# A change to a kernel

A Trainium2 kernel in raw Bass. Each change is traced through the code before it is run; then its result is given, and at the end why.

## The inputs

From the reference program:

~~~python
D_MODEL = 2048
BATCH = 1
SEQ = 256
DEPTH = 1
HEAD_DIM = 128
N_MIX_HEADS = D_MODEL // HEAD_DIM
NSA_HEADS = N_MIX_HEADS // 2
NSA_KV_GROUPS = 2
NSA_HPG = NSA_HEADS // NSA_KV_GROUPS
NSA_CMP_STRIDE = 16
NSA_CMP_LEN = 2 * NSA_CMP_STRIDE
NSA_SEL_BLOCK = 64
NSA_TOPN = 16
NSA_WINDOW = 512
NSA_FORCE_BONUS = 1.0e4
MOBA_HEADS = N_MIX_HEADS - NSA_HEADS
MOBA_BLOCK = 256
MOBA_TOPK = 3
Q_BLK = 64
MEM_LEN = 256
XA_HEADS = 4
XA_DIM = 128
PEER_HEADS = 8
PEER_NKEYS = 128
PEER_NEXPERTS = PEER_NKEYS * PEER_NKEYS
PEER_QDIM = 256
PEER_TOPK = 16
PEER_TOK_BLK = 128
DN_ALPHA = (2 * DEPTH) ** 0.25
DN_BETA = (8 * DEPTH) ** -0.25
LN_EPS = 1e-5
NSA_Q_COLS = NSA_HEADS * HEAD_DIM
NSA_KV_COLS = NSA_KV_GROUPS * HEAD_DIM
NSA_GATE_COLS = NSA_HEADS * 3
MOBA_COLS = MOBA_HEADS * HEAD_DIM
IN_SPLITS = [NSA_Q_COLS] + [NSA_KV_COLS] * 6 + [NSA_GATE_COLS] + [MOBA_COLS] * 3
IN_COLS = sum(IN_SPLITS)
kernel_name = 'nsa_moba_peer_deepnorm_hybrid'
def setup_inputs(seed: int = 0) -> dict:
    key = jax.random.key(seed)
    ks = jax.random.split(key, 24)
    nrm = lambda k, shape, s: jax.random.normal(k, shape, jnp.float32) * s
    L = DEPTH
    return {
        'x': nrm(ks[0], (BATCH, SEQ, D_MODEL), 1.0),
        'mem': nrm(ks[1], (BATCH, MEM_LEN, D_MODEL), 1.0),
        'w_in': nrm(ks[2], (L, D_MODEL, IN_COLS), D_MODEL ** -0.5),
        'cmp_pe_k': nrm(ks[3], (L, NSA_CMP_LEN, HEAD_DIM), 0.1),
        'cmp_w1_k': nrm(ks[4], (L, NSA_CMP_LEN, HEAD_DIM, HEAD_DIM), (NSA_CMP_LEN * HEAD_DIM) ** -0.5),
        'cmp_w2_k': nrm(ks[5], (L, HEAD_DIM, HEAD_DIM), HEAD_DIM ** -0.5),
        'cmp_pe_v': nrm(ks[6], (L, NSA_CMP_LEN, HEAD_DIM), 0.1),
        'cmp_w1_v': nrm(ks[7], (L, NSA_CMP_LEN, HEAD_DIM, HEAD_DIM), (NSA_CMP_LEN * HEAD_DIM) ** -0.5),
        'cmp_w2_v': nrm(ks[8], (L, HEAD_DIM, HEAD_DIM), HEAD_DIM ** -0.5),
        'w_out': nrm(ks[9], (L, NSA_Q_COLS + MOBA_COLS, D_MODEL), DN_BETA * (NSA_Q_COLS + MOBA_COLS) ** -0.5),
        'ln1_g': 1.0 + nrm(ks[10], (L, D_MODEL), 0.01),
        'ln1_b': nrm(ks[11], (L, D_MODEL), 0.01),
        'xa_wq': nrm(ks[12], (L, D_MODEL, XA_HEADS * XA_DIM), D_MODEL ** -0.5),
        'xa_wkv': nrm(ks[13], (L, D_MODEL, 2 * XA_HEADS * XA_DIM), D_MODEL ** -0.5),
        'xa_wo': nrm(ks[14], (L, XA_HEADS * XA_DIM, D_MODEL), DN_BETA * (XA_HEADS * XA_DIM) ** -0.5),
        'ln2_g': 1.0 + nrm(ks[15], (L, D_MODEL), 0.01),
        'ln2_b': nrm(ks[16], (L, D_MODEL), 0.01),
        'peer_wq': nrm(ks[17], (L, D_MODEL, PEER_HEADS * PEER_QDIM), D_MODEL ** -0.5),
        'peer_subkeys': nrm(ks[18], (L, PEER_HEADS, 2, PEER_NKEYS, PEER_QDIM // 2), (PEER_QDIM // 2) ** -0.5),
        'peer_u': nrm(ks[19], (L, PEER_NEXPERTS, D_MODEL), D_MODEL ** -0.5),
        'peer_v': nrm(ks[20], (L, PEER_NEXPERTS, D_MODEL), DN_BETA),
        'ln3_g': 1.0 + nrm(ks[21], (L, D_MODEL), 0.01),
        'ln3_b': nrm(ks[22], (L, D_MODEL), 0.01),
    }
def setup_inputs(seed=0):
    import zlib
    import numpy as np
    out = dict(_drawn_inputs(seed))
    spreads = {}
    factors = {'cmp_pe_k': 7.832, 'ln3_g': 5.529, 'ln3_b': 5.651}
    for name, (base, spread) in spreads.items():
        noise = np.random.default_rng([zlib.crc32(name.encode()), seed]).standard_normal(out[name].shape)
        drawn = base * np.exp(spread * noise) if base else spread * noise
        out[name] = __import__('jax').numpy.asarray(drawn.astype(out[name].dtype))
    for name, factor in factors.items():
        out[name] = (out[name] * factor).astype(out[name].dtype)
    return out
~~~

## The kernel

This version passes the check below. Parts that the changes do not touch are left out, as marked.

~~~python
from contextlib import ExitStack
import concourse.bass as bass
from concourse import mybir
F32 = mybir.dt.float32
F32R = mybir.dt.float32r
U32 = mybir.dt.uint32
ALU = mybir.AluOpType
ACT = mybir.ActivationFunctionType
AX_X = mybir.AxisListType.X
P = 128
T = 256
TT = T // P
D = 2048
KO = D // P
NQ = D // 512
HD = 128
NSA_H, MOBA_H, GROUPS = 8, 8, 2
CMP_STRIDE, CMP_LEN = 16, 32
N_CMP = T // CMP_STRIDE - 1
XA_H = 4
PEER_H, NKEYS, TOPK = 8, 128, 16
SCALE = float(HD) ** -0.5
ALPHA = 2.0 ** 0.25
EPS = 1e-5
# ... lines 25 to 38 left out
S_XO = 77
S_PQ = 81
# ... lines 41 to 49 left out
R = 4
AHEAD = R - 1
RP = 8
RV = 4
RH = 3
ND = 192
# ... lines 56 to 59 left out
N_NQ, N_GATE, N_MQK, N_XK, N_XQ, N_PQ, N_U = 8, 16, 17, 33, 37, 41, 57
B_KS, B_KW, B_NQ, B_MQ = 0, 2, 4, 12
# ... lines 62 to 65 left out
A_XO = A_H1 + XA_H
A_H2 = A_XO + 8
UNITS = 24
DEEP = 3
# ... lines 70 to 79 left out
class Steps:
    def __init__(self, eng, sem):
        self.eng, self.sem, self.n = eng, sem, 0
    def done(self, ins):
        ins.then_inc(self.sem, 1)
        self.n += 1
    def settle(self):
        self.eng.wait_ge(self.sem, self.n)
def build(nc, a):
    with ExitStack() as ctx:
        def sb(name, shape, dt=F32, c=ctx):
            return c.enter_context(nc.sbuf_tensor(name, shape, dt))
        def sem(name):
            return ctx.enter_context(nc.semaphore(name))
        bank = [ctx.enter_context(nc.psum_tensor(f"bank{i}", [P, 512], F32)) for i in range(8)]
        with ExitStack() as c0:
# ... lines 96 to 98 left out
            actT_hi = sb("actT_hi", [P, KO, T], F32R, c0)
            actT_lo = sb("actT_lo", [P, KO, T], F32R, c0)
# ... lines 101 to 109 left out
        ident = sb("ident", [P, P])
        stats = sb("stats", [P, TT, NQ, 6])
        mv2 = sb("mv2", [P, TT, 2])
        rstd = sb("rstd", [P, TT])
# ... lines 114 to 125 left out
        hres = sb("hres", [P, TT, D])
# ... lines 127 to 151 left out
        with ExitStack() as c1:
            gb = sb("gb", [P, 2, D], c=c1)
# ... lines 154 to 166 left out
        h2T = sb("h2T", [P, KO, ND])
# ... lines 168 to 218 left out
        landed = [sem(f"landed{r}") for r in range(R)]
        hi_ready = sem("hi_ready")
        lo_ready = sem("lo_ready")
        slots_done = sem("slots_done")
# ... lines 223 to 230 left out
        dve_nb = sem("dve_nb")
# ... lines 232 to 235 left out
        gb_landed = sem("gb_landed")
        subk_landed = sem("subk_landed")
        act_hi = sem("act_hi")
        act_lo = sem("act_lo")
        pool_step = sem("pool_step")
        consts = sem("consts")
        dve_step = sem("dve_step")
# ... lines 243 to 267 left out
        pv_done = sem("pv_done")
        var_ready = sem("var_ready")
        rstd_ready = sem("rstd_ready")
        ln_ready = sem("ln_ready")
        ht_done = sem("ht_done")
        xs_ready = sem("xs_ready")
        xm_ready = sem("xm_ready")
        xe_done = sem("xe_done")
        xp_ready = sem("xp_ready")
# ... lines 277 to 282 stand in the diff
        te_done = sem("te_done")
        pick_ready = sem("pick_ready")
        idx_psum = sem("idx_psum")
        idx_out = sem("idx_out")
        oh1_ready = sem("oh1_ready")
        oh2_ready = sem("oh2_ready")
        g_mm = sem("g_mm")
        g_out = sem("g_out")
        stage_out = [sem(f"stage_out{i}") for i in range(2)]
# ... lines 292 to 304 left out
        h2_ready = sem("h2_ready")
# ... lines 306 to 318 left out
        def _(sp):
# ... lines 320 to 324 left out
            with sp.Fori(0, rounds) as i:
                for r in range(R):
                    sp.wait_ge(lo_ready, i * R + (r + 1))
                    sp.dma_start(ring_raw[:, r, :], a["stream"][i * R + (R + r)]).then_inc(landed[r], 16)
            for s in range(R + rounds * R, S_U0):
                sp.wait_ge(lo_ready, s - R + 1)
                sp.dma_start(ring_raw[:, s % R, :], a["stream"][s]).then_inc(landed[s % R], 16)
            sp.wait_ge(lo_ready, S_U0)
            for x in range(RP):
                if x == R:
                    sp.wait_ge(slots_done, S_U0)
# ... lines 336 to 352 left out
            for j in range(NQ):
                sp.wait_ge(ln_ready, 16 + 2 * (j + 1))
                cols = slice(j * 512, (j + 1) * 512)
                sp.dma_start(a["out"].rearrange("(t p) d -> p t d", p=P)[:, :, cols], hres[:, :, cols]).then_inc(stored, 16)
            sp.wait_ge(stored, 16 * NQ)
        @block.gpsimd
        def _(pool):
# ... lines 360 to 377 left out
            for h in range(NSA_H):
                pool.tensor_scalar(distc[:, :, h, :], distc[:, :, h, :], SLOPES[2 * h], None, ALU.mult).then_inc(consts, 1)
            pool.wait_ge(act_lo, A_X)
            pool.dma_start(pe_raw[:], a["peT"]).then_inc(const_landed, 16)
            pool.dma_start(w2[:], a["w2"]).then_inc(const_landed, 16)
            for u in range(UNITS):
                pool.wait_ge(r_ready, u + 1)
                for t, (c0, c1) in enumerate(((0, P), (P, 384))):
                    pool.tensor_scalar(z[:, u % DEEP, c0:c1], z[:, u % DEEP, c0:c1], rr[:, u % DEEP, t:t + 1], None,
                                       ALU.mult).then_inc(p_ready, 1)
            pool.wait_ge(act_lo, A_MIX)
            pool.dma_start(hres[:], a["x"]).then_inc(res_landed, 16)
            pool.dma_start(mem_raw[:], a["memT"]).then_inc(mem_landed, 16)
            for k in range(2):
                if k:
                    pool.wait_ge(ln_ready, 8)
                for j, name in enumerate((f"ln{k + 1}_g", f"ln{k + 1}_b")):
                    pool.dma_start(gb[:, j, :], a[name].partition_broadcast(P)).then_inc(gb_landed, 16)
            pool.wait_ge(ln_ready, 16)
            pool.dma_start(subk[:], a["subkT"]).then_inc(subk_landed, 16)
            pool.iota(iota_row[:], [[1, P]], base=0, channel_multiplier=0, allow_small_or_imprecise_dtypes=True).then_inc(consts, 1)
            pool.wait_ge(slots_done, S_U0)
            for half in range(2):
                pool.dma_start(hrow[half * NS:(half + 1) * NS, :], hres[NS:P, 1, :]).then_inc(hrow_landed, 16)
# ... lines 402 to 419 left out
            for j, name in enumerate(("ln3_g", "ln3_b")):
                pool.dma_start(gb3[:, j, :], a[name].partition_broadcast(P)).then_inc(gb_landed, 16)
        @block.tensor
        def _(pe):
            PASSES = ((0, 0), (0, 1), (1, 0))
            ring = (ring_hi, ring_lo)
            act = (actT_hi, actT_lo)
            def block_slot(s, n, lap=None, fresh=None, tiles=(0, KO)):
                if tiles[0] == 0:
                    pe.wait_ge(lo_ready, s + 1 if lap is None else lap + (s + 1))
                for k in range(*tiles):
                    if fresh and k % 4 == 0:
                        pe.wait_ge(act_lo, fresh[k // 4])
                    for i, (w, x) in enumerate(PASSES):
                        last = pe.matmul(bank[n % 2][:, 0:T], ring[w][:, s % R, k * P:(k + 1) * P], act[x][:, k, :],
                                         start=(k == 0 and i == 0), stop=(k == KO - 1 and i == 2))
                if tiles[1] == KO:
                    last.then_inc(slots_done, 1)
            def row_slot(s, q, nq, outs, fresh=None):
                r = s % R
                pe.wait_ge(lo_ready, s + 1)
                if fresh:
                    pe.wait_ge(act_lo, fresh)
                for t in range(TT):
                    for j in range(4):
                        k = 4 * q + j
                        for n, (x, w) in enumerate(PASSES):
                            last = pe.matmul(outs[t][:, :], act[x][:, k, t * P:(t + 1) * P],
                                             ring[w][:, r, j * 512:(j + 1) * 512],
                                             start=(q == 0 and j == 0 and n == 0),
                                             stop=(q == nq - 1 and j == 3 and n == 2))
                last.then_inc(slots_done, 1)
            def pair(m):
                return bank[2 + 2 * (m % 2)], bank[3 + 2 * (m % 2)]
# ... lines 454 to 457 left out
            def compress(kv):
                out = bank[6 + kv]
                pe.wait_ge(blocks_lo, kv + 1)
                for half in range(2):
                    s = (S_W1K, S_W1V)[kv] + half
                    pe.wait_ge(lo_ready, s + 1)
                    for j in range(16):
# ... lines 465 to 468 left out
                        last = pe.matmul(out[:, 0:32], w[1], blocks_hl[:, l, 0, :], start=False, stop=(l == CMP_LEN - 1),
                                         skip_group_check=True)
                    last.then_inc(slots_done, 1)
# ... lines 472 to 485 left out
            for t in range(TT):
                last = pe.transpose(bank[7][:, t * P:(t + 1) * P], gateT[:, t * P:(t + 1) * P], ident[:])
            last.then_inc(gate_psum, 1)
            pe.wait_ge(kc_ready, 1)
            for t in range(TT):
                for h in range(NSA_H):
                    g = h // (NSA_H // GROUPS)
                    c = (t * NSA_H + h) * 16
                    last = pe.matmul(bank[6][:, c:c + 16], qkT[:, B_NQ + h, t * P:(t + 1) * P], kcT[:, 16 * g:16 * g + 16],
                                     start=True, stop=True)
            last.then_inc(sc_psum, 1)
# ... lines 497 to 503 left out
            for h in range(NSA_H):
                last = pe.matmul(bank[4 + h // 4][:, (h % 4) * P:(h % 4 + 1) * P], hid_m[:, h, :], w2[:, 1, :],
                                 start=True, stop=True)
                if h % 4 == 3:
                    last.then_inc(vc_psum, 1)
            pe.wait_ge(pc_ready, 1)
            for t in range(TT):
                last = pe.transpose(bank[7][:, t * P:(t + 1) * P], pc[:, t].rearrange("p h n -> p (h n)"), ident[:])
            last.then_inc(pct_psum, 1)
# ... lines 513 to 518 left out
            def turn(u):
# ... lines 520 to 522 left out
                for i in range(3):
                    last = pe.transpose(bank[6 + u % 2][:, i * P:(i + 1) * P], z[:, u % DEEP, i * P:(i + 1) * P], ident[:])
                last.then_inc(pt_done, 1)
# ... lines 526 to 567 left out
            for j in range(NQ):
                if j >= 2:
                    pe.wait_ge(dve_nb, 2 * (j - 1))
# ... lines 571 to 575 left out
            pe.wait_ge(dve_nb, 6)
            def turn_residual(kq, banks, ready):
                pe.wait_ge(ln_ready, ready)
                for t in range(TT):
                    for i in range(4):
                        k = 4 * kq + i
                        last = pe.transpose(bank[banks[t]][:, i * P:(i + 1) * P], hres[:, t, k * P:(k + 1) * P], ident[:])
                    last.then_inc(ht_done, 1)
            for q in range(4):
                row_slot(S_XV + q, q, 4, pair(7))
                if q == 0:
                    pe.wait_ge(dve_nb, 8)
                if q >= 2:
                    pe.wait_ge(act_lo, A_MEM + 2 * (q - 1))
                turn_residual(q, HT_BANKS[q % 2], 2 * (q + 1))
            for b in range(XA_H):
                pe.wait_ge(tb_out, N_XQ + b - 1)
                block_slot(S_XQ + b, N_XQ + b, fresh=[A_MEM + 2 * (q + 1) for q in range(4)] if b == 0 else None)
            pe.wait_ge(tb_out, N_PQ)
            pe.wait_ge(act_nb, 8)
            for h in range(XA_H):
                for t in range(TT):
                    last = pe.matmul(bank[2 + h][:, t * T:(t + 1) * T], xq[:, h, t * P:(t + 1) * P], xk[:, h, :],
                                     start=True, stop=True)
                last.then_inc(xs_ready, 1)
            for h in range(XA_H):
# ... lines 602 to 604 left out
                for kb in range(2):
                    for t in range(TT):
                        c = kb * T + t * P
                        last = pe.transpose(bank[6 + h % 2][:, c:c + P], xp[:, h, t * T + kb * P:t * T + kb * P + P], ident[:])
                last.then_inc(xt_done, 1)
                pe.wait_ge(xt_out, h + 1)
                if h >= 2:
                    pe.wait_ge(act_lo, A_H1 + h - 1)
                for kb in range(2):
                    last = pe.matmul(bank[h % 2][:, 0:T], xv[:, kb, h * HD:(h + 1) * HD], xpT[:, h % 2, kb * T:(kb + 1) * T],
# ... lines 615 to 632 stand in the diff
            for t in range(TT):
                for b in range(16):
                    last = pe.matmul(bank[4 * t + b // 4][:, (b % 4) * P:(b % 4 + 1) * P], pq[:, b, t * P:(t + 1) * P],
                                     subk[:, b, :], start=True, stop=True)
                last.then_inc(key_psum, 1)
            pe.wait_ge(key_out, 4)
            pe.wait_ge(h2_ready, 8)
            def early_slot(k, tiles=(0, KO)):
                if tiles[0] == 0:
                    pe.wait_ge(tb_out, N_U + k - 1)
                    pe.wait_ge(x_part[k % RP], 16 * (k // RP + 1))
                for ko in range(*tiles):
                    last = pe.matmul(bank[(N_U + k) % 2][:, 0:ND], experts[:, k % RP, ko * P:(ko + 1) * P], h2T[:, ko, :],
                                     start=(ko == 0), stop=(ko == KO - 1))
                if tiles[1] == KO:
                    last.then_inc(u_done, 1)
            for k in range(CHOICE_S - 1):
                early_slot(k)
            for t in range(TT):
                pe.wait_ge(pick_ready, t + 1)
                for c in range(3):
                    last = pe.transpose(bank[2 + t][:, c * P:(c + 1) * P], pick[:, t, c].rearrange("p h k -> p (h k)"), ident[:])
                last.then_inc(idx_psum, 1)
            early_slot(CHOICE_S - 1)
            for n in range(QUADS):
# ... lines 658 to 661 left out
                for j in range(QUAD):
                    last = pe.matmul(bank[4 + n % 4][:, j * P:(j + 1) * P], oh2[:, n % 2, j, :], oh1[:, n % 2, j, :],
                                     start=True, stop=True)
                last.then_inc(g_mm, 1)
# ... lines 666 to 676 left out
            for c in range(N_EARLY):
# ... lines 678 to 681 left out
                for j in V0_LAST if final else V0_FIRST:
# ... lines 683 to 687 left out
                    last = split_products(c % 8, hi[:, cols], lo[:, cols], [bank[b] for b in V0_BANKS[j]], c == 0, final)
                    if final and j != V0_LAST[-1]:
                        last.then_inc(v_bank, 1)
                last.then_inc(v_used, 1)
            def folded(j):
                pe.wait_ge(v_out, 4 + 2 * (NQ * (LATE_G - 1) + j + 1))
                if j >= 2:
                    pe.wait_ge(dve_nb, 16 + j - 1)
# ... lines 696 to 698 left out
            for g in range(LATE_G):
                for i in range(8):
# ... lines 701 to 708 left out
                    for ko in range(KO):
                        last = pe.matmul(bank[(N_U + c) % 2][:, 0:ND], tile[:, ko * P:(ko + 1) * P], h2T[:, ko, :],
                                         start=(ko == 0), stop=(ko == KO - 1))
                    last.then_inc(u_done, 1)
                if g == 0:
                    pe.wait_ge(c_out, NQ)
                for j in range(NQ):
                    pe.wait_ge(v_out, 4 + max(0, 2 * (NQ * g + j - 1)))
                    for half in range(2):
# ... lines 718 to 720 left out
                        for c4 in range(4):
# ... lines 722 to 724 left out
                            cols = slice(c4 * 512, (c4 + 1) * 512)
                            last = split_products(c, hi[:, cols], lo[:, cols], pair(j), c == 0, c == 7)
                        last.then_inc(v_used, 1)
# ... lines 728 to 731 left out
            folded(NQ - 1)
        @block.scalar
        def _(act):
            st = Steps(act, act_step)
            def high(s, lap=None):
                r, laps = s % R, 16 * (s // R + 1)
                act.wait_ge(landed[r], laps if lap is None else lap * (16 // R) + laps)
                if lap is not None:
                    act.wait_ge(slots_done, lap + (s - AHEAD))
# ... lines 741 to 749 stand in the diff
                    act.copy(dst(t), bank[2 + 2 * (m % 2) + t][:, :]).then_inc(act_nb, 1)
            def block_out(s, n, dst, scale=None, lap=None):
                act.wait_ge(slots_done, s + 1 if lap is None else lap + (s + 1))
                if scale is None:
                    ins = act.copy(dst, bank[n % 2][:, 0:T])
                else:
                    ins = act.mul(dst, bank[n % 2][:, 0:T], scale)
                ins.then_inc(tb_out, 1)
            for k in range(4):
                q = slice(4 * k, 4 * k + 4)
                act.wait_ge(x_landed[k], 16)
                act.copy(actT_hi[:, q, :], act_raw[:, q, :]).then_inc(act_hi, 1)
                if k < AHEAD:
                    high(k)
            for n in range(8):
                high(n + AHEAD)
                if n == 0:
                    act.wait_ge(act_lo, A_X)
                block_out(n, n, cmpT[:, n, 0:T] if n < 4 else qkT[:, n - 4, :])
            def blocks_high(kv):
                act.wait_ge(blocks_ready, kv + 1)
                act.copy(blocks_hl[:, :, 0, :], blocks[:]).then_inc(blocks_hi, 1)
            def hidden(kv):
                act.wait_ge(slots_done, (S_W1K, S_W1V)[kv] + 2)
                act.copy(hpart[:, kv, :], bank[6 + kv][:, 32:64]).then_inc(hid_part, 1)
# ... lines 775 to 777 left out
            for s in range(S_W1K, S_NQ):
                high(s + AHEAD)
            hidden(0)
            blocks_high(1)
            for b in range(NSA_H):
                high(S_NQ + b + AHEAD)
                block_out(S_NQ + b, N_NQ + b, qkT[:, B_NQ + b, :], SCALE)
            act.wait_ge(kc_psum, 1)
            act.copy(kcT[:], bank[6][:, 128:160]).then_inc(kc_ready, 1)
# ... lines 787 to 804 left out
            for b in range(2):
                act.wait_ge(vc_psum, b + 1)
                act.copy(vcm[:, 4 * b:4 * b + 4, :].rearrange("p h d -> p (h d)"), bank[4 + b][:, :]).then_inc(vc_ready, 1)
            act.wait_ge(pct_psum, 1)
            act.copy(pcT[:], bank[7][:, 0:T]).then_inc(pct_ready, 1)
# ... lines 810 to 815 left out
            def turned_out(u):
# ... lines 817 to 819 left out
                act.copy(pT[:, u % 2, :], bank[6 + u % 2][:, 0:384]).then_inc(pt_out, 1)
            def out_of_bank(u):
                h, i, kind = units[u][2], u // 3, u % 3
                if kind:
                    act.wait_ge(pv_done, u + 1)
                    act.copy(heads[:, h, :], bank[3 if kind == 2 else 2][:, 0:T]).then_inc(head_out, 1)
# ... lines 826 to 843 left out
            act.wait_ge(slots_done, S_WOUT)
            for k in range(4):
                q = slice(4 * k, 4 * k + 4)
                act.wait_ge(head_out, 16)
                act.copy(actT_hi[:, q, :], heads[:, q, :]).then_inc(act_hi, 1)
            for s in range(S_WOUT, S_XK):
                high(s + AHEAD)
                if s >= S_XK - 4:
                    k = s - (S_XK - 4)
                    q = slice(4 * k, 4 * k + 4)
                    act.wait_ge(mem_landed, 16)
                    act.wait_ge(slots_done, s + 1)
                    act.copy(actT_hi[:, q, :], mem_raw[:, q, :]).then_inc(act_hi, 1)
            high(S_XK + AHEAD)
            deviation(1)
            for b in range(XA_H):
                if b:
                    high(S_XK + b + AHEAD)
                block_out(S_XK + b, N_XK + b, xk[:, b, :])
            def residual_high(kq, first):
                for t in range(TT):
                    act.wait_ge(ht_done, first + 2 * kq + t + 1)
                    act.copy(actT_hi[:, 4 * kq:4 * kq + 4, t * P:(t + 1) * P],
                             bank[HT_BANKS[kq % 2][t]][:].rearrange("p (k t) -> p k t", k=4)).then_inc(act_hi, 1)
            for q in range(4):
                high(S_XV + q + AHEAD)
                act.wait_ge(slots_done, S_XV + q + 1)
                residual_high(q, 0)
            rows_out(S_XV + 3, 7, lambda t: xv[:, t, :])
            for b in range(XA_H):
                high(S_XQ + b + AHEAD)
                block_out(S_XQ + b, N_XQ + b, xq[:, b, :])
            for h in range(XA_H):
                act.wait_ge(xm_ready, h + 1)
                for t in range(TT):
                    act.activation(xp[:, h, t * T:(t + 1) * T], bank[2 + h][:, t * T:(t + 1) * T], ACT.Exp,
                                   bias=xm[:, h, t:t + 1], scale=SCALE, accum_out=xr[:, h, t:t + 1]).then_inc(xe_done, 1)
            for h in range(XA_H):
                act.wait_ge(xt_done, h + 1)
                if h >= 2:
                    act.wait_ge(xo_done, h - 1)
# ... lines 885 to 900 stand in the diff
                block_out(S_PQ + b, N_PQ + b, pq[:, b, :])
            act.wait_ge(key_psum, 1)
            for i in range(4):
                act.copy(sc[:, 4 * i:4 * i + 4, :].rearrange("p b k -> p (b k)"), bank[i][:, :]).then_inc(key_out, 1)
            def early_activation(k):
                act.wait_ge(u_done, k + 1)
                act.activation(early_chunk(k), bank[(N_U + k) % 2][:, 0:ND], ACT.Gelu_apprx_tanh).then_inc(tb_out, 1)
            for k in range(CHOICE_S):
                early_activation(k)
# ... lines 910 to 913 left out
                if k == CHOICE_S - 2:
                    for t in range(TT):
                        act.wait_ge(idx_psum, t + 1)
                        act.copy(idxT[:, :, t * P:(t + 1) * P],
                                 bank[2 + t][:, 0:384].rearrange("p (c t) -> p c t", c=3)).then_inc(idx_out, 1)
            for n in range(QUADS):
# ... lines 920 to 924 left out
                act.copy(stage[:, b, :, q4 * QUAD:(q4 + 1) * QUAD],
# ... lines 926 to 935 left out
            def v_high(m):
# ... lines 937 to 942 left out
                act.copy(v_split(m)[0], tile).then_inc(v_hi, 1)
            def w_high(c):
# ... lines 945 to 947 left out
                act.copy(w_split[:, c % 8, 0:ND], wt[:, c % 2, :]).then_inc(w_hi, 1)
# ... lines 949 to 967 left out
            for n, j in enumerate(V0_LAST):
                if n < NQ - 1:
# ... lines 970 to 972 left out
                act.copy(accC[:, j * 512:(j + 1) * 512], bank[V0_BANKS[j][1]][:, :]).then_inc(c_out, 1)
            for g in range(EARLY_G, GROUPS_P):
                for i in range(8):
# ... lines 976 to 978 left out
                    act.activation(ga[:, i % 2, :], bank[(N_U + i) % 2][:, 0:ND], ACT.Gelu_apprx_tanh).then_inc(tb_out, 1)
                    if i:
                        w_high(c - 1)
                    if 3 <= i < 3 + RH:
                        v_high(8 * g + i - 3)
                w_high(8 * g + 7)
                for i in range(8):
                    if i + RH < 8:
                        v_high(8 * g + i + RH)
# ... lines 988 to 994 stand in the diff
            def low(s, lap=None):
                r = s % R
                dve.wait_ge(hi_ready, s + 1 if lap is None else lap + (s + 1))
                dve.tensor_tensor(ring_lo[:, r, :], ring_raw[:, r, :], ring_hi[:, r, :].bitcast(F32),
                                  ALU.subtract).then_inc(lo_ready, 1)
            def part(ap, src):
                return dve.tensor_tensor(ap[1], src, ap[0].bitcast(F32), ALU.subtract)
            for k in range(4):
                q = slice(4 * k, 4 * k + 4)
                dve.wait_ge(act_hi, k + 1)
                part((actT_hi[:, q, :], actT_lo[:, q, :]), act_raw[:, q, :]).then_inc(act_lo, 1)
                if k < AHEAD:
                    low(k)
            dve.wait_ge(act_lo, A_X)
            st.done(dve.memset(cmpT[:, :, T:], 0.0))
            for s in range(4):
                low(s + AHEAD)
            def blocks_sum(kv):
                dve.wait_ge(const_landed, 32)
                for g in range(GROUPS):
                    src = cmpT[:, 2 * kv + g, 0:CW]
                    windows = bass.AP(src.tensor, src.offset, [src.ap[0], [1, CMP_LEN], [CMP_STRIDE, 16]])
                    ins = dve.tensor_tensor(blocks[:, :, 16 * g:16 * g + 16], windows,
                                            pe_raw[:, kv, :].unsqueeze(2).broadcast_to([P, CMP_LEN, 16]), ALU.add)
                    st.done(ins)
                st.settle()
                dve.sem_inc(blocks_ready, 1)
            def blocks_low(kv):
                dve.wait_ge(blocks_hi, kv + 1)
                part((blocks_hl[:, :, 0, :], blocks_hl[:, :, 1, :]), blocks[:]).then_inc(blocks_lo, 1)
            def hidden_sum(kv):
                dve.wait_ge(hid_part, kv + 1)
                dve.tensor_tensor(hpart[:, kv, :], hpart[:, kv, :], bank[6 + kv][:, 0:32], ALU.add).then_inc(hid_sum, 1)
# ... lines 1028 to 1067 left out
            dve.tensor_tensor(thn(zc), thn(zc), wide(mc), ALU.subtract).then_inc(zc_ready, 1)
# ... lines 1069 to 1086 left out
            def biased(u):
# ... lines 1088 to 1092 left out
                dve.scalar_tensor_tensor(out=z[:, u % DEEP, :], in0=dist[:], scalar=slope, in1=bank[4 + u % 2][:, 0:384],
                                         op0=ALU.mult, op1=ALU.add).then_inc(z_done, 1)
# ... lines 1095 to 1110 left out
            def moba_blocks(upto):
                nonlocal done
                while done < min(upto, 2 * MOBA_H):
                    low(S_MQK + done + AHEAD)
# ... lines 1115 to 1125 left out
            def add_rows(s, bank0, j, scale, nb, stat):
                for t in range(TT):
                    h = hres[:, t, j * 512:(j + 1) * 512]
                    dve.scalar_tensor_tensor(out=h, in0=h, scalar=scale, in1=bank[bank0 + t][:, :], op0=ALU.mult,
                                             op1=ALU.add).then_inc(dve_nb, 1)
                if stat:
                    dve.wait_ge(dve_nb, nb)
                    for t in range(TT):
                        st.done(dve.bn_stats(stats[:, t, j, :], hres[:, t, j * 512:(j + 1) * 512]))
            def norm(gains, n, meanwhile=()):
                spare = list(meanwhile)
                st.settle()
                for t in range(TT):
                    st.done(dve.bn_aggr(mv2[:, t, :], stats[:, t].rearrange("p j c -> p (j c)")))
                st.settle()
                st.done(dve.tensor_scalar(rstd[:], mv2[:, :, 1], EPS, None, ALU.add))
                st.settle()
                dve.reciprocal(rstd[:], rstd[:]).then_inc(var_ready, 1)
# ... lines 1144 to 1152 stand in the diff
                        for t in range(TT):
                            st.done(dve.scalar_tensor_tensor(out=hres[:, t, c], in0=hres[:, t, c], scalar=mv2[:, t, 0:1],
                                                             in1=gains[:, 0, c], op0=ALU.subtract, op1=ALU.mult))
                    if j:
                        c = slice((j - 1) * 512, j * 512)
                        dve.wait_ge(dve_step, marked)
                        for t in range(TT):
                            dve.scalar_tensor_tensor(out=hres[:, t, c], in0=hres[:, t, c], scalar=rstd[:, t:t + 1],
                                                     in1=gains[:, 1, c], op0=ALU.mult, op1=ALU.add).then_inc(ln_ready, 1)
                    if spare and j == 2:
                        spare.pop(0)()
            def add_folded(j):
                h = hres[:, 1, j * 512:(j + 1) * 512]
                dve.wait_ge(back_ready, j + 1)
                dve.scalar_tensor_tensor(out=h, in0=h, scalar=ALPHA, in1=bank[6 + j % 2][:, :], op0=ALU.mult,
                                         op1=ALU.add).then_inc(dve_nb, 1)
                dve.wait_ge(dve_nb, 16 + j + 1)
                st.done(dve.bn_stats(stats[:, 1, j, :], h))
# ... lines 1171 to 1178 stand in the diff
            for k in range(4):
                q = slice(4 * k, 4 * k + 4)
                dve.wait_ge(act_hi, A_X + k + 1)
                part((actT_hi[:, q, :], actT_lo[:, q, :]), heads[:, q, :]).then_inc(act_lo, 1)
            for j in range(NQ):
                for q in range(4):
                    s = S_WOUT + 4 * j + q
                    low(s + AHEAD)
                    if j == NQ - 1:
                        k = slice(4 * q, 4 * q + 4)
                        dve.wait_ge(act_hi, A_MIX + q + 1)
                        part((actT_hi[:, k, :], actT_lo[:, k, :]), mem_raw[:, k, :]).then_inc(act_lo, 1)
                dve.wait_ge(slots_done, s + 1)
                dve.wait_ge(res_landed, 16)
                add_rows(s, 2 + 2 * ((3 + j) % 2), j, ALPHA, 2 * (j + 1), True)
            norm(gb, 1, [lambda: low(S_XK + AHEAD), lambda: low(S_XK + 1 + AHEAD)])
            for s in range(S_XK + 2, S_XV):
                low(s + AHEAD)
            for q in range(4):
                low(S_XV + q + AHEAD)
                residual_low(q, A_MEM)
            for s in range(S_XQ, S_XO):
                low(s + AHEAD)
            for h in range(XA_H):
                dve.wait_ge(xs_ready, h + 1)
                st.done(dve.tensor_reduce(xm[:, h, :], bank[2 + h][:].rearrange("p (t k) -> p t k", t=TT), AX_X, ALU.max))
                st.settle()
                dve.tensor_scalar(xm[:, h, :], xm[:, h, :], -SCALE, None, ALU.mult).then_inc(xm_ready, 1)
            for h in range(XA_H):
                dve.wait_ge(xe_done, 2 * (h + 1))
                st.done(dve.reciprocal(xr[:, h, :], xr[:, h, :]))
                st.settle()
                for t in range(TT):
                    dve.tensor_scalar(xp[:, h, t * T:(t + 1) * T], xp[:, h, t * T:(t + 1) * T], xr[:, h, t:t + 1], None,
                                      ALU.mult).then_inc(xp_ready, 1)
# ... lines 1214 to 1229 stand in the diff
                st.settle()
                for b in range(n):
                    st.done(dve.max_index(index(b, 0), top(b, 0), values(b)))
                for b in range(n):
                    st.done(dve.match_replace(values(b), top(b, 0), values(b), TAKEN))
                st.settle()
                for b in range(n):
                    st.done(dve.max(top(b, 1), values(b)))
                st.settle()
                for b in range(n):
                    st.done(dve.max_index(index(b, 1), top(b, 1), values(b)))
                st.settle()
            for t in (1, 0):
# ... lines 1243 to 1248 left out
                st.done(dve.tensor_tensor(cand, halves[:, :, 0, :].unsqueeze(3).broadcast_to(SQUARES),
                                          halves[:, :, 1, :].unsqueeze(2).broadcast_to(SQUARES), ALU.add))
                st.settle()
# ... lines 1252 to 1257 left out
                st.settle()
                st.done(dve.tensor_copy(tjf[:], tji[:]))
                spread = lambda ap: ap.unsqueeze(2).broadcast_to([P, PEER_H, TOPK])
                dve.tensor_tensor(tv[:, t], tv[:, t], spread(gsum[:, t]), ALU.subtract).then_inc(tv_ready, 1)
                st.settle()
# ... lines 1263 to 1285 left out
            for t in range(TT):
                dve.tensor_tensor(pick[:, t, 2], pick[:, t, 2], spread(gsum[:, t]), ALU.mult).then_inc(pick_ready, 1)
# ... lines 1288 to 1290 left out
            def gathered(n):
# ... lines 1292 to 1294 left out
                if n == GATHERS:
                    dve.wait_ge(wpair_gelu, 1)
                    dve.wait_ge(gpair_landed, 32)
                    dve.tensor_tensor(wpair[:], wpair[:], gpair[:], ALU.mult).then_inc(wpair_ready, 1)
# ... lines 1299 to 1330 left out
            def v_low(m):
                hi, lo = v_split(m)
                dve.wait_ge(v_hi, m + 1)
                dve.tensor_tensor(lo, raw_slot(v_slot(m))[0], hi.bitcast(F32), ALU.subtract).then_inc(v_lo, 1)
            def gated(src, c):
# ... lines 1336 to 1340 left out
                dve.tensor_tensor(staged(wt[:, c % 2, :]), staged(src), gbuf[:, c // 4 % 2, :, c % 4, :],
                                  ALU.mult).then_inc(wt_ready, 1)
            def w_low(c):
# ... lines 1344 to 1346 left out
                dve.tensor_tensor(w[:, 2 * P:3 * P], whole[:, 0:P], w[:, 0:P].bitcast(F32), ALU.subtract).then_inc(w_ready, 1)
            def gather_experts(g, j):
# ... lines 1349 to 1351 left out
                dve.wait_ge(v_out, 4 + max(0, 2 * (NQ * (g - EARLY_G - 1) + j + 1)))
                dve.tensor_tensor(hres[:, 0, cols], hres[:, 0, cols], bank[outs[0]][:, :], ALU.add).then_inc(v_out, 1)
                dve.tensor_tensor(accC[:, cols], accC[:, cols], bank[outs[1]][:, :], ALU.add).then_inc(v_out, 1)
# ... lines 1355 to 1373 left out
            for n, j in enumerate(V0_LAST):
                if n < NQ - 1:
# ... lines 1376 to 1378 left out
                h = hres[:, 0, j * 512:(j + 1) * 512]
                dve.scalar_tensor_tensor(out=h, in0=h, scalar=ALPHA, in1=bank[V0_BANKS[j][0]][:, :], op0=ALU.mult,
                                         op1=ALU.add).then_inc(v_out, 1)
            dve.wait_ge(c_out, NQ)
            for g in range(EARLY_G, GROUPS_P):
# ... lines 1384 to 1395 left out
                for i in range(8):
                    if i % 2:
                        j = i // 2
                        gather_experts(g, j)
                        if last_group:
                            dve.wait_ge(v_out, 4 + 2 * (NQ * (LATE_G - 1) + j) + 1)
                            st.done(dve.bn_stats(stats[:, 0, j, :], hres[:, 0, j * 512:(j + 1) * 512]))
                            if j:
                                add_folded(j - 1)
                    if i + RH < 8:
                        v_low(8 * g + i + RH)
                    gathers(before + IN_LATE_U + (IN_LATE - IN_LATE_U) * (i + 1) // 8)
# ... lines 1408 to 1413 stand in the diff
def causal_units():
    units = []
    for h in range(NSA_H):
        g = h // (NSA_H // GROUPS)
        units.append((B_NQ + h, B_KS + g, h, g * HD))
        units.append((B_NQ + h, B_KW + g, h, 256 + g * HD))
        units.append((B_MQ + 2 * h, B_MQ + 2 * h + 1, NSA_H + h, 512 + h * HD))
    return units
def lay_out(x):
# ... lines 1423 to 1445 left out
    stream[S_XQ:S_XO] = columns(f["xa_wq"][0])
    stream[S_XO:S_PQ] = rows(f["xa_wo"][0])
# ... lines 1448 to 1456 left out
    turned = lambda z: np.ascontiguousarray(z[0].T.reshape(KO, P, T).transpose(1, 0, 2))
# ... lines 1458 to 1479 left out
~~~

## The check

Each version is built for the chip and then run in the instruction-level simulator with its race detector on. The run must end, and the outputs must be finite and agree with the reference within bounds. A version can fail by a data race, a semaphore race, a deadlock, NaN or inf, wrong values, a read of memory that it has not written, or a refusal by the build. The simulator fills memory that was never written with NaN and refuses most reads of bytes that still belong to an earlier tile. The race detector takes semaphore waits and drains, with what follows from them, as order. Queue order serves between TensorE's matmuls and transposes, except in the row-tile case below; on another engine it does not order a compute instruction's write after an earlier compute instruction's read, whatever the distance. It also counts as data races, when nothing orders them, two engines on one PSUM bank and 32-partition quadrant, reads included; two matmuls from different row tiles of one tiling mode into one bank and quadrant; and two Pool instructions in which different Q7 cores both read or both write the same 16 partitions, the cores being counted from each operand's start partition. A wait on an engine's compute instruction covers its earlier compute instructions. Most reads of SBUF or PSUM bytes last written under another tensor's name are refused, padding included.

## Change 1, to the kernel above

~~~diff
--- before.py
+++ after.py
@@ -277,6 +277,7 @@
         xt_done = sem("xt_done")
         xt_out = sem("xt_out")
         xo_done = sem("xo_done")
+        xo_first = sem("xo_first")
         key_psum = sem("key_psum")
         key_out = sem("key_out")
         tv_ready = sem("tv_ready")
@@ -615,18 +616,27 @@
                                      start=(kb == 0), stop=(kb == 1))
                 last.then_inc(xo_done, 1)
             pe.wait_ge(act_lo, A_XO)
-            for j in range(NQ):
-                if j >= 2:
-                    pe.wait_ge(dve_nb, 8 + 2 * (j - 1))
-                row_slot(S_XO + j, 0, 1, pair(8 + j))
-            for q in range(4):
-                if q >= 2:
-                    pe.wait_ge(act_lo, A_XO + 2 * (q - 1))
-                    pe.wait_ge(h2_ready, 2 * (q - 1))
-                turn_residual(q, HT_BANKS[q % 2], 8 + 2 * (q + 1))
+            for t in range(TT):
+                for j in range(NQ):
+                    r = (S_XO + j) % R
+                    if t == 0:
+                        pe.wait_ge(lo_ready, S_XO + j + 1)
+                    for i in range(4):
+                        for n, (x, w) in enumerate(PASSES):
+                            last = pe.matmul(bank[XO_BANKS[t][j]][:, :], act[x][:, i, t * P:(t + 1) * P],
+                                             ring[w][:, r, i * 512:(i + 1) * 512], start=(i == 0 and n == 0),
+                                             stop=(i == 3 and n == 2))
+                    last.then_inc(slots_done if t else xo_first, 1)
+            for t in range(TT):
+                for q in range(4):
+                    pe.wait_ge(ln_ready, 8 + 4 * t + q + 1)
+                    for i in range(4):
+                        k = 4 * q + i
+                        last = pe.transpose(bank[XO_BANKS[t][q]][:, i * P:(i + 1) * P], hres[:, t, k * P:(k + 1) * P], ident[:])
+                    last.then_inc(ht_done, 1)
             for b in range(16):
                 pe.wait_ge(tb_out, N_PQ + b - 1)
-                block_slot(S_PQ + b, N_PQ + b, fresh=[A_XO + 2 * (q + 1) for q in range(4)] if b == 0 else None)
+                block_slot(S_PQ + b, N_PQ + b, fresh=[A_XO + 4 + q + 1 for q in range(4)] if b == 0 else None)
             pe.wait_ge(tb_out, N_U)
             pe.wait_ge(dve_nb, 16)
             pe.wait_ge(subk_landed, 16)
@@ -741,9 +751,9 @@
                 elif s >= R:
                     act.wait_ge(slots_done, s - AHEAD)
                 act.copy(ring_hi[:, r, :], ring_raw[:, r, :]).then_inc(hi_ready, 1)
-            def deviation(n):
+            def deviation(n, t=slice(0, TT)):
                 act.wait_ge(var_ready, n)
-                act.activation(rstd[:], rstd[:], ACT.Sqrt).then_inc(rstd_ready, 1)
+                act.activation(rstd[:, t], rstd[:, t], ACT.Sqrt).then_inc(rstd_ready, 1)
             def rows_out(s, m, dst):
                 act.wait_ge(slots_done, s + 1)
                 for t in range(TT):
@@ -885,16 +895,24 @@
                 act.copy(xpT[:, h % 2, :], bank[6 + h % 2][:, :]).then_inc(xt_out, 1)
                 act.wait_ge(xo_done, h + 1)
                 act.copy(actT_hi[:, h, :], bank[h % 2][:, 0:T]).then_inc(act_hi, 1)
-            for j in range(NQ):
+            high(S_XO + AHEAD)
+            deviation(2, slice(0, 1))
+            for j in range(1, NQ):
                 high(S_XO + j + AHEAD)
-            deviation(2)
+            def turned_high(t, q):
+                n = (P, ND - P)[t]
+                act.wait_ge(ht_done, 8 + 4 * t + q + 1)
+                turned = bank[XO_BANKS[t][q]][:].rearrange("p (k t) -> p k t", k=4)
+                act.copy(actT_hi[:, 4 * q:4 * q + 4, t * P:(t + 1) * P], turned).then_inc(act_hi, 1)
+                act.copy(h2T[:, 4 * q:4 * q + 4, t * P:t * P + n], turned[:, :, 0:n]).then_inc(h2_ready, 1)
             act.wait_ge(slots_done, S_PQ)
+            turned_high(0, 0)
+            turned_high(0, 1)
+            deviation(3, slice(1, 2))
+            turned_high(0, 2)
+            turned_high(0, 3)
             for q in range(4):
-                for t, n in ((0, P), (1, ND - P)):
-                    act.wait_ge(ht_done, 8 + 2 * q + t + 1)
-                    turned = bank[HT_BANKS[q % 2][t]][:].rearrange("p (k t) -> p k t", k=4)
-                    act.copy(actT_hi[:, 4 * q:4 * q + 4, t * P:(t + 1) * P], turned).then_inc(act_hi, 1)
-                    act.copy(h2T[:, 4 * q:4 * q + 4, t * P:t * P + n], turned[:, :, 0:n]).then_inc(h2_ready, 1)
+                turned_high(1, q)
             for b in range(16):
                 if b + AHEAD < 16:
                     high(S_PQ + b + AHEAD)
@@ -988,7 +1006,7 @@
                 if g == GELU_G:
                     act.wait_ge(row_used, GATHERS)
                     act.activation(wpair[:], apair[:], ACT.Gelu_apprx_tanh).then_inc(wpair_gelu, 1)
-            deviation(3)
+            deviation(4)
         @block.vector
         def _(dve):
             st = Steps(dve, dve_step)
@@ -1144,9 +1162,10 @@
                 if spare:
                     spare.pop(0)()
                 dve.wait_ge(gb_landed, 32 * n)
+                turn = n if n == 1 else n + 1
                 for j in range(NQ + 1):
                     if j == 1:
-                        dve.wait_ge(rstd_ready, n)
+                        dve.wait_ge(rstd_ready, turn)
                     marked = st.n
                     if j < NQ:
                         c = slice(j * 512, (j + 1) * 512)
@@ -1171,8 +1190,6 @@
             def residual_low(kq, hi_first):
                 for t in range(TT):
                     dve.wait_ge(act_hi, hi_first + 2 * kq + t + 1)
-                    if hi_first == A_XO:
-                        dve.wait_ge(h2_ready, 2 * kq + t + 1)
                     sl = (slice(None), slice(4 * kq, 4 * kq + 4), slice(t * P, (t + 1) * P))
                     part((actT_hi[sl], actT_lo[sl]),
                          bank[HT_BANKS[kq % 2][t]][:].rearrange("p (k t) -> p k t", k=4)).then_inc(act_lo, 1)
@@ -1214,16 +1231,57 @@
             for h in range(XA_H):
                 dve.wait_ge(act_hi, A_H1 + h + 1)
                 part((actT_hi[:, h, :], actT_lo[:, h, :]), bank[h % 2][:, 0:T]).then_inc(act_lo, 1)
+            def add_half(t, j):
+                dve.wait_ge(slots_done if t else xo_first, S_XO + j + 1 if t else j + 1)
+                h = hres[:, t, j * 512:(j + 1) * 512]
+                dve.scalar_tensor_tensor(out=h, in0=h, scalar=ALPHA, in1=bank[XO_BANKS[t][j]][:, :], op0=ALU.mult,
+                                         op1=ALU.add).then_inc(dve_nb, 1)
+                dve.wait_ge(dve_nb, 8 + 4 * t + j + 1)
+                st.done(dve.bn_stats(stats[:, t, j, :], h))
+            def half_variance(t):
+                st.settle()
+                st.done(dve.bn_aggr(mv2[:, t, :], stats[:, t].rearrange("p j c -> p (j c)")))
+                st.settle()
+                st.done(dve.tensor_scalar(rstd[:, t:t + 1], mv2[:, t, 1:2], EPS, None, ALU.add))
+                st.settle()
+                dve.reciprocal(rstd[:, t:t + 1], rstd[:, t:t + 1]).then_inc(var_ready, 1)
+            def half_norm(t):
+                dve.wait_ge(gb_landed, 64)
+                for j in range(NQ + 1):
+                    marked = st.n
+                    if j < NQ:
+                        h = hres[:, t, j * 512:(j + 1) * 512]
+                        st.done(dve.scalar_tensor_tensor(out=h, in0=h, scalar=mv2[:, t, 0:1], in1=gb[:, 0, j * 512:(j + 1) * 512],
+                                                         op0=ALU.subtract, op1=ALU.mult))
+                    if j:
+                        h = hres[:, t, (j - 1) * 512:j * 512]
+                        dve.wait_ge(dve_step, marked)
+                        dve.wait_ge(rstd_ready, 2 + t)
+                        dve.scalar_tensor_tensor(out=h, in0=h, scalar=rstd[:, t:t + 1], in1=gb[:, 1, (j - 1) * 512:j * 512],
+                                                 op0=ALU.mult, op1=ALU.add).then_inc(ln_ready, 1)
+            def half_low(t, q):
+                dve.wait_ge(act_hi, A_XO + 4 * t + q + 1)
+                dve.wait_ge(h2_ready, 4 * t + q + 1)
+                sl = (slice(None), slice(4 * q, 4 * q + 4), slice(t * P, (t + 1) * P))
+                part((actT_hi[sl], actT_lo[sl]),
+                     bank[XO_BANKS[t][q]][:].rearrange("p (k t) -> p k t", k=4)).then_inc(act_lo, 1)
+            low(S_XO + AHEAD)
             for j in range(NQ):
-                s = S_XO + j
-                low(s + AHEAD)
-                dve.wait_ge(slots_done, s + 1)
-                add_rows(s, 2 + 2 * (j % 2), j, ALPHA, 8 + 2 * (j + 1), True)
-            norm(gb, 2)
-            for q in range(4):
-                residual_low(q, A_XO)
-            for b in range(16 - AHEAD):
-                low(S_PQ + b + AHEAD)
+                add_half(0, j)
+            half_variance(0)
+            add_half(1, 0)
+            half_norm(0)
+            add_half(1, 1)
+            low(S_PQ)
+            add_half(1, 2)
+            add_half(1, 3)
+            half_variance(1)
+            half_norm(1)
+            for t in range(TT):
+                for q in range(4):
+                    half_low(t, q)
+            for b in range(1, 16):
+                low(S_PQ + b)
             def best16(n, values, top, index):
                 for b in range(n):
                     st.done(dve.max(top(b, 0), values(b)))
@@ -1408,6 +1466,7 @@
             add_folded(NQ - 1)
             norm(gb3, 3)
 HT_BANKS = ((6, 7), (2, 3))
+XO_BANKS = ((2, 3, 4, 5), (6, 7, 0, 1))
 V0_BANKS = ((2, 3), (4, 5), (6, 7), (0, 1))
 V0_FIRST = (0, 1, 2, 3)
 V0_LAST = (3, 0, 1, 2)
~~~

### Trace

**Step 1. The hunks in order.**
- A new semaphore `xo_first`.
- PE: `row_slot(S_XO + j, ...)` over pairs becomes a t-then-j loop into `bank[XO_BANKS[t][j]]`. `turn_residual` becomes a t-then-q loop into `XO_BANKS[t][q]`. The `fresh` values of block b = 0 become `A_XO + 4 + q + 1`.
- ACT: `deviation` takes a column slice.
- ACT: `high(80)` comes first, then `deviation(2, slice(0, 1))`, then `high(81..83)`. `turned_high(t, q)` replaces the q/t loop, with `deviation(3, slice(1, 2))` inside it.
- ACT: the final `deviation(3)` becomes `deviation(4)`.
- DVE `norm`: waits `rstd_ready` at `turn`, which is 1 or 4.
- DVE `residual_low`: loses its `h2_ready` branch.
- DVE: `add_half`, `half_variance`, `half_norm` and `half_low` replace `add_rows`, `norm(gb, 2)` and `residual_low(q, A_XO)`; the `low` calls are reordered.
- `XO_BANKS = ((2, 3, 4, 5), (6, 7, 0, 1))`.

**Step 2. Projection matmuls: are the eight banks free when written?**
Before them stands `pe.wait_ge(act_lo, A_XO)`. That DVE part for h = 3 follows its wait on `act_hi`, so it covers ACT's Exp reads of banks 2 to 5, ACT's copies from banks 6, 7, 0 and 1, and DVE's own reads of banks 0 and 1. Each (t, j) then has its own bank, so the removed wait `dve_nb, 8 + 2 * (j - 1)` is not needed here. This closes on `act_lo, A_XO`.

**Step 3. Ring slots and possible deadlock.**
PE at t = 0 waits `lo_ready` 78, 79, 80, 81. Earlier `low` calls reach slot 79, and DVE's new `low(80)` needs `hi_ready` 81. ACT's `high(80)` waits `slots_done` 77 and precedes `deviation(2)`, so it runs without `var_ready`.

At t = 0 the matmuls increment `xo_first` to 1..4, and at t = 1 they increment `slots_done` to 78..81. `high(81)` waits 78, so ring slot 1 is not overwritten before both halves have used it. DVE's `low(81)` needs `high(81)`, which stands after `deviation(2)`. That needs `var_ready` 2 from `half_variance(0)`, already issued by then. No cycle.

`low(82..96)` come after `half_low`. PE block b = 0 needs only `lo_ready` 82, given by `low(81)`. Every `high` up to 96 has a matching `low`.

**Step 4. Counts.**
- `ln_ready`: 8 after norm 1, 9..12 from `half_norm(0)`, 13..16 from `half_norm(1)`. PE waits 8 + 4t + q + 1 = 9..16, which matches.
- `ht_done`: 9..16, matching `turned_high`.
- `act_hi` and `act_lo`: eight each, ending at `A_H2`.
- `h2_ready`: ends at 8, as PE later waits.
- `dve_nb`: 9..16, with PE waiting 16.
- `var_ready`: 1, 2, 3, 4, matching `deviation(1..4)`; `rstd_ready` in `norm(gb3, 3)` is 4.
- `gb_landed` 64 is two gain pairs.

All agree.

**Step 5. DVE's own hazards.**
`half_variance(0)` rewrites `rstd[:, 0:1]`, which norm 1 read in instructions signalling `ln_ready`. PE waited `ln_ready` 8 before its last residual transposes, and ACT and DVE followed through `ht_done` and `act_hi`, so those reads are ordered. In `half_norm`, the second operation on a chunk waits `dve_step, marked`, covering the first. The first write of `hres` follows the `bn_stats` read through `st.settle()`. `add_half` waits on `dve_nb` before its `bn_stats`. These hold.

**Step 6. Transposes of t = 0 into banks 2 to 5.**
The transpose for q waits `ln_ready` 9 + q. DVE's `add_half(0, q)`, which reads bank 2 + q, comes earlier on DVE and is therefore covered. The t = 1 transposes into 6, 7, 0 and 1 wait 13 + q, after `add_half(1, q)`. Fine on the writing side.

**Step 7. Who reads those banks before the next write?**
The next PE work is `block_slot(S_PQ + b, N_PQ + b, ...)`, writing `bank[n % 2][:, 0:T]`. With `N_PQ` = 41, b = 0 writes bank 41 % 2 = 1. `XO_BANKS[1][3]` is also bank 1, holding the transposed columns 1536..2047 of the second token half. Formerly `HT_BANKS` used 6, 7, 2 and 3, never 0 or 1.

Does anything hold the k = 0 matmul until bank 1 has been read? Its waits are:
- `tb_out, N_PQ + b - 1` = 40, satisfied by the XQ `block_out` calls.
- `lo_ready` 82, from `low(81)`, well before the t = 1 turns.
- `act_lo, fresh[0]` = `A_XO` + 5, the increment of `half_low(1, 0)`.

`half_low(1, 0)` waits `act_hi` `A_XO` + 5 and `h2_ready` 5, both given by `turned_high(1, 0)`. The readers of bank 1 are the two copies in `turned_high(1, 3)` and the subtract in `half_low(1, 3)`, both later on their engines. The wait that would cover them, `fresh[3]` = `A_XO` + 8, is taken only at k = 12. By then 36 matmuls have written bank 1, columns 0..255, the first with `start`.

Thus PE's write and the ACT and DVE reads of bank 1 are unordered. The Trainium skill's PSUM page treats a TensorE write beside another engine's read in one bank and quadrant as a collision; here the bytes coincide too.

**Step 8. The neighbour, bank 0.**
Block b = 1 writes bank 0, which holds (t = 1, q = 2). It waits `tb_out` 41, whose ACT `block_out` follows all `turned_high` calls, and PE has already waited `A_XO` + 8 inside b = 0. That one closes.

**Step 9. Weighing.**
No deadlock or build refusal appears in the printed lines. The certain fault is the first matmuls of block b = 0 writing bank 1 while `turned_high(1, 3)` and `half_low(1, 3)` still have to read it. Wrong values would follow from the overwritten transpose, but the race detector should report the unordered accesses first. The forecast is a data race.

Verdict before the run: it fails with a data race (chance of passing: 3 in 100).

### Result

The version failed with a data race.

~~~text
PsumBankConflict: PSUM bank conflict (core 0): PE WRITE(bank1) and the earlier Activation READ(bank1) both use PSUM bank 1, partitions 0-31, and nothing orders them: the earlier instruction is Activation instruction #288 and engine PE is only synchronized with Activation instructions through #282.
Prior Instruction I-11839 : ACT TensorCopy out=[dt.float32@h2T_set+2432:[[3072, 128], [192, 4], [1, 64]]] in=[dt.float32@bank1_set:[[512, 128], [128, 4], [1, 64]]]  update:S[h2_ready]++1
Current Instruction I-4825 :  PE Matmult wait:S[act_lo]>=29 out=[dt.float32@bank1_set:[[512, 128], [1, 256]]] in=[dt.float32r@actT_hi_set:[[4096, 128], [1, 256]], dt.float32r@ring_hi_set+2048:[[8192, 128], [1, 128]]] start_tensor_calc=True stop_tensor_calc=False tile_size=(128, 128) tile_position=(0, 0) 
~~~

## Trying a fix

Step 7 found this: PE's matmul is b = 0's first, its `act_lo` 29 being `A_XO` + 5; ACT #288 is `turned_high(1, 3)`'s `h2T` copy, while PE's knowledge ends at #282, from `turned_high(1, 0)`. Bank 1 should hold q = 0, which that wait covers.

~~~diff
--- before.py
+++ after.py
@@ -1467,5 +1467,5 @@
             norm(gb3, 3)
 HT_BANKS = ((6, 7), (2, 3))
-XO_BANKS = ((2, 3, 4, 5), (6, 7, 0, 1))
+XO_BANKS = ((2, 3, 4, 5), (1, 6, 7, 0))
 V0_BANKS = ((2, 3), (4, 5), (6, 7), (0, 1))
 V0_FIRST = (0, 1, 2, 3)
~~~

With bank 1 at (1, 0), `fresh[0]` covers both ACT copies and the DVE subtract before b = 0 writes it. Bank 0 at (1, 3) is covered by `fresh[3]` and `tb_out` 41 before b = 1. Projections start after `A_XO`, which frees all eight banks, and no count changes. The remaining risk is a later fault hidden so far, perhaps in left-out lines; a pass is likely. Chance of passing: 90 in 100.

The patched version passed the check.

The run confirms that bank 1 at (1, 0) closes the race; the patched version was not run on a chip. It cures the fault: the existing `act_lo` wait now follows bank 1's readers, no wait is added, and nothing of the change is given up.

The forecast's "`fresh[3]` and `tb_out` 41" is half false: the last XQ block already raised `tb_out` to 41, so of the two only `fresh[3]`, taken inside b = 0, covers bank 0.

## Why change 1 failed

The deciding rule is the simulator's, and that of the Trainium skill's PSUM page: two engines may not use one bank and quadrant together. A wait that delivers a matmul's operand protects its output bank only if that bank's last readers come before it.

Before the change these residual transposes stood in banks 6, 7, 2 and 3, and `A_XO` had covered the last readers of banks 0 and 1. A chip would be harmed: the access can collide, or the matmul can overwrite columns not yet copied (not run).

The trace in hindsight. The forecast of a data race was right, and by the true cause: step 7 decided it.

Step 8 is false in "It waits `tb_out` 41, whose ACT `block_out` follows all `turned_high` calls". The last XQ block, n = 40, already raised `tb_out` to 41, and PE had waited for that before the scores; the PQ block's own `block_out` raises it to 42. Bank 0 closes through the `act_lo` waits inside b = 0: `A_XO` + 7, taken at k = 8, already covers (1, 2), and so does `A_XO` + 8, which the step also gave. The patched version rests on `A_XO` + 8 for (1, 3), and it passed.

No verdict rested on left-out lines.

To carry over. When a change gives a value new PSUM banks, look up the next instruction that writes each of those banks, and check that the waits before it cover the last read of that bank on every other engine, not merely the operand pieces it consumes.
